# A change to a kernel

A Trainium2 kernel in raw Bass. Each change is traced through the code before it is run; then its result is given, and at the end why.

## The inputs

From the reference program:

~~~python
D_MODEL = 1024
BATCH = 1
SEQ = 256
DEPTH = 2
N_EVEN = (DEPTH + 1) // 2
N_ODD = DEPTH // 2
CONV_WIDTH = 4
NORM_EPS = 1e-6
LRU_WIDTH = D_MODEL
LRU_BLOCKS = 16
LRU_BLOCK = LRU_WIDTH // LRU_BLOCKS
LRU_C = 8.0
SSD_WIDTH = D_MODEL
SSD_HEAD_DIM = 64
SSD_HEADS = SSD_WIDTH // SSD_HEAD_DIM
SSD_GROUPS = 2
SSD_STATE = 128
SSD_CHUNK = 128
SSD_CONV_CH = SSD_WIDTH + 2 * SSD_GROUPS * SSD_STATE
REC_IN = 2 * LRU_WIDTH + SSD_WIDTH + SSD_CONV_CH + SSD_HEADS
REC_OUT = LRU_WIDTH + SSD_WIDTH
ATT_HEADS = 16
ATT_HEAD_DIM = D_MODEL // ATT_HEADS
ATT_WIDTH = ATT_HEADS * ATT_HEAD_DIM
ROPE_DIM = ATT_HEAD_DIM // 4
ROPE_THETA = 500000.0
DILATED_PATTERNS = ((128, 1), (512, 4), (2048, 16))
FFN_HIDDEN = -(-8 * D_MODEL // (3 * 256)) * 256
CHUNK = 64
Q_BLOCK = 128
MLA_HEADS = 8
MLA_Q_LORA = 512
MLA_KV_LORA = 256
MLA_NOPE = 128
MLA_ROPE = 64
MLA_V = 128
MLA_WIDTH = MLA_HEADS * MLA_V
ROPE_BASE = 10000.0
RWKV_HEAD = 64
RWKV_HEADS = D_MODEL // RWKV_HEAD
GLA_HEADS = 4
def setup_inputs(seed=0):
    out = dict(first_inputs(seed))
    for name, value in second_inputs(seed + 1).items():
        if name != "x":
            out[name + "_2"] = value
    return out
def setup_inputs(seed=0):
    import zlib
    import numpy as np
    out = dict(_drawn_inputs(seed))
    spreads = {}
    factors = {'lru_b_r': 8.0,
     'lru_b_i': 8.0,
     'att_norm': 3.026,
     'att_q_norm': 5.515,
     'att_k_norm': 5.918,
     'norm_post_2': 3.047,
     'rwkv_k_a_2': 4.559,
     'rwkv_r_k_2': 4.173}
    for name, (base, spread) in spreads.items():
        noise = np.random.default_rng([zlib.crc32(name.encode()), seed]).standard_normal(out[name].shape)
        drawn = base * np.exp(spread * noise) if base else spread * noise
        out[name] = jnp.asarray(drawn.astype(out[name].dtype))
    for name, factor in factors.items():
        out[name] = (out[name] * factor).astype(out[name].dtype)
    return out
~~~

## The kernel

This version passes the check below. Parts that the changes do not touch are left out, as marked.

~~~python
from contextlib import ExitStack
import numpy as np
import concourse.bass as bass
from concourse import mybir
F32 = mybir.dt.float32
F32R = mybir.dt.float32r
I32 = mybir.dt.int32
ALU = mybir.AluOpType
ACT = mybir.ActivationFunctionType
AX = mybir.AxisListType.X
P = 128
T = 256
TT = T // P
D = 1024
DK = D // P
# ... lines 16 to 19 left out
CH = 64
CAUSAL = P + T
# ... lines 22 to 48 left out
    chunks = np.where(k // CH <= q // CH, 0.0, 1e30)
# ... lines 50 to 70 left out
    at, n = {}, 0
    for name, a in parts.items():
        at[name] = (n, n + a.shape[1])
# ... lines 74 to 85 left out
    at, pack, row = {}, 0, 0
# ... lines 87 to 89 left out
        at[name] = (pack, row, n)
# ... lines 91 to 103 left out
        self.sem, self.counts = sem, {}
    def due(self, eng, n=1):
        k = self.counts[id(eng)] = self.counts.get(id(eng), 0) + n
        return k
# ... lines 108 to 117 left out
def program(nc, A, out, stop=None):
    with ExitStack() as ctx:
        def sem(name):
            return Count(ctx.enter_context(nc.semaphore(name)))
        def flat(x):
            return x.rearrange("p a b -> p (a b)")
# ... lines 124 to 131 left out
        X_SHIFT, H_SHIFT, HIDDEN_SHIFT = (16, 16), (16, 16), (48, 48)
# ... lines 133 to 136 left out
        def buf(*shape):
            n = int(np.prod(shape))
            at = place[0]
            place[0] += n
            assert place[0] <= AR, ("the arena is too small", place[0])
            v = common[:, at:at + n] if at < COMMON else arena[:, at - COMMON:at - COMMON + n]
            if len(shape) == 2:
                v = v.rearrange("p (a b) -> p a b", a=shape[0])
            if len(shape) == 3:
                v = v.rearrange("p (a b c) -> p a b c", a=shape[0], b=shape[1])
            return v
# ... lines 148 to 154 left out
        def rounded(*shape, at=None):
            n = int(np.prod(shape))
            if at is None:
                at = aligned()
                place[0] += n
            assert COMMON <= at and at + n <= AR, ("the arena is too small", at)
            views_made[0] += 1
            with ExitStack() as room:
                if at > COMMON:
                    room.enter_context(nc.sbuf_tensor(f"below_{views_made[0]}", [P, at - COMMON], F32))
                v = room.enter_context(nc.sbuf_tensor(f"rounded_{views_made[0]}", [P, n], F32R))
            return shaped(v[:, :], shape)
# ... lines 167 to 177 left out
        def const(name):
            return cst[:, CONST_AT[name][0]:CONST_AT[name][1]]
        ident, ones, ones64, half, tri = (const(n) for n in ("ident", "ones", "ones64", "half", "tri"))
        cols = buf(PACKS * P)
        def col(name, i=0, n=1):
            name, _, l = name.partition("/")
            pack, row, rows = VEC_AT[name]
            at = pack * P + row + i + (int(l) * (rows // 2) if l else 0)
            return cols[:, at:at + n]
# ... lines 187 to 246 left out
        MX, SM = [buf(TT) for _ in range(2)], [buf(TT) for _ in range(4)]
# ... lines 248 to 256 left out
        lent = place[0]
# ... lines 258 to 260 left out
        UNIT_RAW, UNIT_LOW = zip(*[in_place(UNIT) for _ in range(RAWS)])
        assert place[0] == base + WHOLE
        M, M_LOW = in_place(DK, T)
        GT = buf(DK, T)
        XOUT = flat(M).rearrange("p (t d) -> p t d", t=TT)
        GPRE, GPOST = ([m[:, n * 8:n * 8 + 8] for m in MODS] for n in (1, 2))
        WL, GL = buf(T + 1), buf(T)
# ... lines 268 to 272 left out
        QN, KN, ZM, OM, SQM = (buf(DK, T) for _ in range(5))
        ROTM = OM[:, 0:4]
        VM = buf(TT, D)
        at_scores = place[0]
        MSC, MPR, MPT = ([buf(CAUSAL) for _ in range(n)] for n in (2, 3, 2))
        MMX, MSM = [buf(TT) for _ in range(2)], [buf(TT) for _ in range(3)]
# ... lines 279 to 295 left out
        OG_HIGH = rounded(DK, T)
        place[0] = second_base
        raw = [buf(DK, T + 1) for _ in range(3)]
        R_LOW = rounded(DK, T, at=aligned() + DK * T)
        KQ, KR_, BDF = buf(2, DK, T), buf(DK, T), buf(DK, T)
        KKDD, R = KQ[:, 0], KQ[:, 1]
        AA, SW, CC = BDF, KKDD, raw[2][:, :, 1:]
# ... lines 303 to 310 stand in the diff
        ST = [buf(DK, CH) for _ in range(2 * TT)]
        at_products = place[0]
# ... lines 313 to 315 left out
        place[0] = max(after_products, after_preparation)
        AN = [None, buf(16, CH)]
        ECEND = buf(DK, 4)
        KAI, KEPT = buf(8), buf(24)
        assert place[0] <= AR
        place[0] = after_preparation
        R_HIGH = rounded(DK, T)
# ... lines 323 to 337 left out
        KKD, V_, BONUS = (x[:, :, 0:T] for x in raw)
        KFACTOR = flat(W2).rearrange("p (a b) -> p a b", a=DK)
# ... lines 340 to 348 left out
        taken = [sem("half_taken_a"), sem("half_taken_b")]
# ... lines 350 to 354 left out
        vector_step, scalar_step = sem("vector_step_done"), sem("scalar_step_done")
# ... lines 356 to 377 left out
        decays = sem("decays")
        fronts_zeroed = sem("fronts_zeroed")
# ... lines 380 to 385 left out
        head_rms = sem("head_rms")
        head_squares = sem("head_squares")
        heads_out = sem("heads_out")
# ... lines 389 to 398 left out
        lora_gates = sem("lora_gates")
        lora_mixed = sem("lora_mixed")
        lora_ready = sem("lora_ready")
# ... lines 402 to 419 left out
        rms_ready = sem("rms_ready")
        rows_landed = sem("rows_landed")
# ... lines 422 to 427 stand in the diff
        act_squares, squares_added = sem("act_squares"), sem("squares_added")
        ssd_conv_done = sem("ssd_conv_done")
# ... lines 430 to 487 left out
        def halves(s, job):
            return (job.at + job.n + 1 - s) // 2
# ... lines 490 to 500 left out
            def through(self, more=0):
                return self.first + self.units - 1 + more
# ... lines 503 to 522 left out
        def multiply_units(job, units=None, pieces=None, after=None):
            units = list(range(job.units) if units is None else units)
            if pieces:
                first_units_by_pieces(job, *pieces)
                units = units[2:]
            for i in units:
                multiply_unit(job, i)
                if after:
                    after(i)
# ... lines 532 to 592 left out
        def high_act(through):
            while high_by_act[0] and high_by_act[0][0] <= through:
                high_parts(act, lambda to, frm: act.activation(to, frm, ACT.Copy), high_by_act[0].pop(0), unit_high_s)
        def split_v(through):
            while split_left[0] and split_left[0][0] <= through:
                u = split_left[0].pop(0)
                done = unit_high if job_of[u].high == "vector" else unit_high_s
                if done is unit_high:
                    high_parts(dve, dve.tensor_copy, u, unit_high)
                dve.wait_ge(done.sem, done.due(dve))
                raw = raw_view(job_of[u], u, UNIT_RAW)
                dve.tensor_tensor(raw_view(job_of[u], u, UNIT_LOW), raw, high_view(job_of[u], u).bitcast(F32), ALU.subtract)\
                   .then_inc(unit_low.sem, 1)
        def take_units(eng, job, step, before=None, only=None):
            for i in range(job.n) if only is None else only:
                if before:
                    before(i)
                s = (job.at + i) % 2
                eng.wait_ge(unit_used.sem, job.done(i))
                step(i, psum[s].rearrange("p (a b) -> p a b", a=2), taken[s].sem, (job.at + i) // 2)
        def high_before(job, more):
            return lambda i: high_act(job.done(i) - 1 + more)
        def split_before(job, more):
            return lambda i: split_v(job.done(i) - 1 + more)
# ... lines 617 to 622 left out
        def two(dst, i, lo=0, n=T):
            if isinstance(i, int):
                return dst[:, 2 * i:2 * i + 2, lo:lo + n]
            return dst[:, bass.ds(i * 2, 2), lo:lo + n]
# ... lines 627 to 630 left out
        def keep(dst, func, lo=0):
            return lambda i, bank, done, rounds: act.activation(two(dst, i, lo), bank, func).then_inc(done, 1)
        def keep_tokens(dst):
            return lambda i, bank, done, rounds: act.activation(tokens(dst, i), bank, ACT.Copy).then_inc(done, 1)
        def add_to_x(i, bank, done, rounds):
            dve.tensor_tensor(two(X, i), bank, two(X, i), ALU.add).then_inc(done, 1)
# ... lines 637 to 763 left out
        def softplus_v(x, a, b, c, dst, meanwhile=None):
# ... lines 765 to 834 left out
        def second_jobs(l):
# ... lines 836 to 838 left out
            ukv = A["mla_w_ukv_2"][l].rearrange("(k p) (h c) -> p k h c", p=P, c=256)
# ... lines 840 to 842 left out
            def proj(name, n, high=None, at=0):
                return Stream(n, 2 * n, HX if high else H, columns(w, IN_AT[name] + at * COLS), high=high)
            def merge(name, rhs, high=None):
                return Stream(4, 8, rhs, columns(A[name][l], 0), high=high)
# ... lines 847 to 852 left out
            def head_loads(v, kt, heads, lo, c):
                return lambda i, slot: [(slot[:, k, :].rearrange("p (h c) -> p h c", h=heads),
                                         v[:, k, i * heads:(i + 1) * heads, lo:lo + c]) for k in range(kt)]
            QX, KX = (CQ_HIGH, CQ_LOW), (CKV_HIGH, CKV_LOW)
            return {
                "cq": proj("cq", 2, "vector"), "ckv": proj("ckv", 1, "vector"),
# ... lines 859 to 861 left out
                "mz": proj("mz", 4, "vector"), "ga": proj("ga", 4, "vector"),
                "uqn": Stream(4, 4, QX, head_loads(uq, 4, 2, 0, 128), kt=4, width=COLS, high="vector", per=4),
# ... lines 864 to 871 stand in the diff
                "ro": merge("rwkv_w_o_2", (R_HIGH, R_LOW), "scalar"),
                "gv": Stream(4, 8, HX, gv_loads, kt=4, width=COLS, high="vector", by_token=True),
                "gz": proj("gz", 4, "vector"), "gc": proj("gc", 4, "scalar"),
                "go": merge("gla_w_o_2", (OG_HIGH, OG_LOW), "scalar"),
                "out": merge("w_out_2", (M_HIGH, M_LOW), "scalar"),
            }
        second = [second_jobs(l) for l in range(2)]
        at = 0
# ... lines 880 to 883 left out
        at, job_of = 0, []
# ... lines 885 to 893 left out
        def native_pieces_pe(job, ks, ready):
            s, rounds = job.at % 2, job.at // 2
            for k in ks:
                if k == 0:
                    for i in range(2):
                        pe.wait_ge(unit_landed[(job.first + i) % RAWS].sem, landed_units(job.first + i))
                    pe.wait_ge(taken[s].sem, rounds)
                pe.wait_ge(ready.sem, ready.due(pe))
                for i in range(2):
                    last = pe.matmul(psum[s][:, i * T:i * T + T], raw_view(job, job.first + i, UNIT_RAW)[:, k, :], job.rhs[:, k, :],
                                     start=(i, k) == (0, 0), stop=k == job.kt - 1, skip_group_check=True)
                    if k == job.kt - 1:
                        last.then_inc(unit_used.sem, 1)
        def attend_pe(heads, score, value, turned, taken, meanwhile):
            for i in range(heads + 4):
# ... lines 909 to 912 left out
                if 3 <= i < heads + 3:
# ... lines 914 to 916 left out
                if i >= 4:
                    pe.wait_ge(probs_turned.sem, probs_turned.due(pe))
                    bank, free, done = taken.fill()
                    pe.wait_ge(free.sem, free.due(pe))
                    pt = turned[1][(i - 4) % 2]
# ... lines 922 to 928 stand in the diff
                    dve.wait_ge(full.sem, full.due(dve))
                    dve.scalar_tensor_tensor(sc[i % 2], bank[:, 0:CAUSAL], -scale, mask, ALU.mult, ALU.add)\
                       .then_inc(free.sem, 1)
                    dve.wait_ge(free.sem, free.due(dve))
                    for t in range(TT):
                        sig = scores_ready if t else vector_step
                        dve.tensor_reduce(mx[i % 2][:, t:t + 1], sc[i % 2][:, ROWS[t]], axis=AX, op=ALU.min)\
                           .then_inc(sig.sem, 1)
                        dve.wait_ge(sig.sem, sig.due(dve))
                if 1 <= i <= heads:
                    dve.wait_ge(probs_ready.sem, probs_ready.due(dve))
                    sums = sm[(i - 1) % 3]
                    dve.reciprocal(sums, sums)\
                       .then_inc(sums_inverted.sem, 1)
                    dve.wait_ge(sums_inverted.sem, sums_inverted.due(dve))
                if i >= 4 and take:
# ... lines 945 to 950 stand in the diff
                for t in range(TT):
                    scaled_rows = pr[i % 3][:, ROWS[t]]
                    gp.tensor_scalar(scaled_rows, scaled_rows, sm[i % 3][:, t:t + 1], None, ALU.mult)\
                      .then_inc(probs_scaled.sem, 1)
        def attend_act(heads, sc, pr, pt, mx, sm, meanwhile):
            for i in range(heads + 4):
                if 3 <= i < heads + 3:
# ... lines 958 to 963 left out
                if i < heads:
                    act.wait_ge(scores_ready.sem, scores_ready.due(act))
                    n = i % 2
                    for t in range(TT):
                        sig = probs_ready if t else scalar_step
                        act.activation(pr[i % 3][:, ROWS[t]], sc[n][:, ROWS[t]], ACT.Exp, bias=mx[n][:, t:t + 1],
                            scale=-1.0, accum_out=sm[i % 3][:, t:t + 1])\
# ... lines 971 to 974 left out
        def pair_scores_of_heads_pe(p):
            pair = [vbanks.fill() for _ in range(2)]
# ... lines 977 to 1016 left out
        def attend_pairs_v():
# ... lines 1018 to 1033 left out
            def take(p):
# ... lines 1035 to 1039 left out
                dve.nop().then_inc(heads_out.sem, 1)
# ... lines 1041 to 1057 left out
        def attend_pairs_act():
            def exponentials(h):
                act.wait_ge(scores_ready.sem, scores_ready.due(act))
                for t in range(TT):
                    sig = probs_ready if t else scalar_step
                    act.activation(PR[h % 4][:, ROWS[t]], SC[h % 2][:, ROWS[t]], ACT.Exp, bias=MX[h % 2][:, t:t + 1],
                        scale=-1.0, accum_out=SM[h % 4][:, t:t + 1])\
# ... lines 1065 to 1305 left out
        def mla_pe(j, l):
# ... lines 1307 to 1314 left out
            pe.matmul(bank[:, 0:T], const("mla_rot"), KR[:, 0, :], start=True, stop=True).then_inc(done, 1)
# ... lines 1316 to 1323 left out
            for k in range(0, 4, 2):
                bank, free, done = vbanks.fill()
                pe.wait_ge(free.sem, free.due(pe))
                pe.matmul(bank, const("mla_rot"), flat(QR[:, k:k + 2, :]), start=True, stop=True).then_inc(done, 1)
# ... lines 1328 to 1331 left out
            def score(h, bank):
                for t in range(TT):
                    here = slice(t * P, t * P + P)
# ... lines 1335 to 1337 left out
            def meanwhile(i):
                if i == 1:
                    multiply_units(j["ukv"], range(1, 2))
                if i == 3:
                    for s in range(2):
                        pe.wait_ge(taken[s].sem, (j["ukv"].at + 2 + 1 - s) // 2)
# ... lines 1344 to 1356 stand in the diff
                pe.wait_ge(free.sem, free.due(pe))
            return [bank for bank, _, _ in pair], [done for _, _, done in pair]
        feat = [slice(e * CH, e * CH + CH) for e in range(2)]
        def tile_of(x, t):
            return x[:, :, t * P:t * P + P]
        def lower_scores_pe(t):
            kkd, bd = tile_of(KKDD, t), tile_of(BDF, t)
# ... lines 1364 to 1559 left out
        def lora_pair_pe(k):
            bank, done = fill_both(abanks)
            for n in range(2):
                for e in range(2):
                    last = pe.matmul(bank[e][:, n * T:n * T + T], flat(W2)[feat[e], (k + n) * P:(k + n) * P + P], WL[feat[e], 1:], start=True, stop=True)
                    if n:
# ... lines 1566 to 1582 stand in the diff
            multiply_units(j["gb0"])
            pe.wait_ge(tile_operands.sem, tile_operands.due(pe))
            chunk_tiles_pe(j)
# ... lines 1586 to 1866 left out
        def ssd_decays_v(t, through=None):
# ... lines 1868 to 2091 left out
        def scaled_halves_v(job, dst, more, only):
            def step(i, bank, done, rounds):
                dve.tensor_tensor(two(dst, i), bank, over(STAT[:, 0, :], 2, T), ALU.mult).then_inc(done, 1)
            take_units(dve, job, step, split_before(job, more), only)
            for s in range(2):
                dve.wait_ge(taken[s].sem, (job.at + only[-1] + 2 - s) // 2)
        def norm_heads_v(x, gain):
            dve.wait_ge(head_rms.sem, head_rms.due(dve))
# ... lines 2100 to 2185 left out
        def merge_v(job, tmp, more, after=None):
            def step(i, bank, done, rounds):
# ... lines 2188 to 2191 left out
                dve.tensor_tensor(two(M, i), two(M, i), tile, ALU.add).then_inc(merged.sem, 1)
# ... lines 2193 to 2196 left out
        def mix_lora_v(j, l):
            dve.wait_ge(taken[0].sem, halves(0, j["gl"]))
            dve.wait_ge(taken[1].sem, halves(1, j["gl"]))
            before = SQR[:, 0, :]
            dve.tensor_tensor(before, WL[:, 0:T], WL[:, 1:T + 1], ALU.subtract)\
               .then_inc(vector_step.sem, 1)
            dve.wait_ge(vector_step.sem, vector_step.due(dve))
            dve.scalar_tensor_tensor(before, before, col(f"rwkv_mu_2/{l}", 24), WL[:, 1:T + 1], ALU.mult, ALU.add)\
               .then_inc(vector_step.sem, 1)
            dve.wait_ge(vector_step.sem, vector_step.due(dve))
            dve.tensor_copy(WL[:, 1:T + 1], before)\
               .then_inc(lora_mixed.sem, 1)
            dve.wait_ge(lora_mixed.sem, lora_mixed.due(dve))
        def mla_v(j, l):
            n2 = lambda n: f"{n}_2/{l}"
# ... lines 2212 to 2233 left out
            for x, nt in ((KR, 1), (QR, 4)):
# ... lines 2235 to 2255 left out
                if x is KR:
# ... lines 2257 to 2261 left out
            dve.wait_ge(taken[1].sem, halves(1, j["mz"]))
            def take(h, bank, free):
                dve.tensor_tensor(OM[:, h, :], bank, ZM[:, h, :], ALU.mult)\
# ... lines 2265 to 2276 stand in the diff
            dve.wait_ge(sig.sem, sig.due(dve))
        KAPPA = float(np.exp(np.float64(-0.5)))
        def keep_v(dst, bank, free):
# ... lines 2280 to 2283 left out
        def level_v(t, n, half):
            for e in range(2):
                bank, full, free = vbanks.empty()
                dve.wait_ge(full.sem, full.due(dve))
                dve.copy_predicated(IU[t][:, half * 4:half * 4 + 4, e, 0, :], over(const(f"level{n}"), 4, CH).bitcast(I32),
# ... lines 2289 to 2297 left out
        def first_level_v(t, half):
            for e in range(2):
                bank, full, free = vbanks.empty()
                dve.wait_ge(full.sem, full.due(dve))
                mask = const("level0_upto").rearrange("p (x c) -> p x c", x=2).unsqueeze(1).to_broadcast([P, 4, 2, CH]).bitcast(I32)
# ... lines 2303 to 2312 left out
        def later_scores_v(t, half):
            for e in range(2):
                bank, full, free = vbanks.empty()
                dve.wait_ge(full.sem, full.due(dve))
                mask = const("before_upto").rearrange("p (x c) -> p x c", x=2).unsqueeze(1).to_broadcast([P, 4, 2, CH])
# ... lines 2318 to 2333 left out
        def first_inverse_values_v():
            early, late = slice(0, CH), slice(CH, P)
            pair = [vbanks.empty() for _ in range(2)]
# ... lines 2337 to 2353 left out
        def state_values_v(c):
            rows = slice(c * CH, c * CH + CH)
            for e in range(2):
                bank, full, free = vbanks.empty()
                dve.wait_ge(full.sem, full.due(dve))
                heads = slice(e * DK, e * DK + DK)
# ... lines 2360 to 2375 left out
        def tile_out_v(t):
            pair = [vbanks.empty() for _ in range(2)]
# ... lines 2378 to 2398 left out
        def norm_rows_v():
            dve.wait_ge(head_rms.sem, head_rms.due(dve))
# ... lines 2401 to 2424 left out
        def chunk_tiles_v(j):
# ... lines 2426 to 2439 left out
            dve.tensor_tensor(HX[1], H, HX[0].bitcast(F32), ALU.subtract)\
# ... lines 2441 to 2445 left out
            state_values_v(1)
            split_v(j["gq"].first)
# ... lines 2448 to 2500 stand in the diff
                dve.tensor_scalar(flat(SQR[:, k:k + 2, :]), bank, 1e-24, None, ALU.max)\
# ... lines 2502 to 2507 stand in the diff
            add_before_v(R, raw[1], receptance_mixed)
            split_v(j["v"].first + 3)
            dve.tensor_tensor(RK, R, KR_, ALU.mult)\
               .then_inc(vector_step.sem, 1)
            dve.wait_ge(vector_step.sem, vector_step.due(dve))
            split_v(j["v"].first + 4)
            dve.tensor_tensor(RK, RK, along(col(n2("rwkv_r_k"), 0, 8), DK, T), ALU.mult)\
# ... lines 2515 to 2552 stand in the diff
            dve.wait_ge(vector_step.sem, vector_step.due(dve))
            dve.memset(flat(ST[0]), 0.0)\
# ... lines 2555 to 2588 left out
        def gate_in_v(j, l):
            n2 = lambda n: f"{n}_2/{l}"
# ... lines 2591 to 2616 left out
        def gla_v(j, l):
            n2 = lambda n: f"{n}_2/{l}"
# ... lines 2619 to 2698 left out
        def layer_scales_v(l):
            n2 = lambda n: f"{n}_2/{l}"
# ... lines 2701 to 2772 left out
        def take_in_act():
            logarithms_act()
            act.dma_start(cst[:, 0:FIRST_CONST], A["const"][:, 0:FIRST_CONST]).then_inc(first_constants.sem, 16)
# ... lines 2776 to 2778 left out
        def load_rows_and_constants():
# ... lines 2780 to 2786 left out
            sp.dma_start(cst[:, FIRST_CONST:], A["const"][:, FIRST_CONST:]).then_inc(later_constants.sem, 16)
# ... lines 2788 to 2807 left out
        def keep_and_tap(raw, dst, w, b, half=0):
            def step(i, bank, done, rounds):
                i += half
                act.activation(two(raw, i, 3), bank, ACT.Copy).then_inc(done, 1)
# ... lines 2812 to 2946 left out
        def head_scales_act(through=None):
# ... lines 2948 to 2955 left out
            act.activation(flat(RS), flat(RS), ACT.Exp, scale=-0.5)\
               .then_inc(head_rms.sem, 1)
            act.wait_ge(head_rms.sem, head_rms.due(act))
# ... lines 2959 to 3001 left out
        def mla_act(j, l):
# ... lines 3003 to 3020 left out
            take_units(act, j["ga"], keep(GT, ACT.Sigmoid), high_before(j["ga"], 2))
            take_units(act, j["uqn"], keep(QN, ACT.Copy), high_before(j["uqn"], 2))
            take_units(act, j["uqr"], keep(QR, ACT.Copy), high_before(j["uqr"], 2))
            take_units(act, j["ukn"], keep(KN, ACT.Copy), high_before(j["ukn"], 2))
# ... lines 3025 to 3042 stand in the diff
                for gate, name, (bank, full, free) in zip((SW, AA), ("rwkv_w0", "rwkv_a0"), pair):
                    act.wait_ge(full.sem, full.due(act))
                    for n in range(2):
                        last = act.activation(gate[:, k + n, :], bank[:, n * T:n * T + T], ACT.Sigmoid, bias=col(n2(name), k + n))
                    last.then_inc(free.sem, 1)
                    act.wait_ge(free.sem, free.due(act))
                act.nop().then_inc(lora_gates.sem, 1)
            def keep_shares(ahead, here, mu):
                def step(i, bank, done, rounds):
                    for n in (2 * i, 2 * i + 1):
                        act.activation(ahead[:, n, 1:], bank[:, n % 2, :], ACT.Copy, scale=col(n2("rwkv_mu"), mu + n))
                        last = act.activation(here[:, n, :], bank[:, n % 2, :], ACT.Copy, scale=KEPT[:, mu + n:mu + n + 1])
# ... lines 3055 to 3074 stand in the diff
            act.activation(E1, CC, ACT.Exp, scale=-KAPPA)\
               .then_inc(scalar_step.sem, 1)
# ... lines 3077 to 3106 stand in the diff
            take_units(act, j["v"], keep_v_, only=range(2, 3))
            for k in range(0, DK, 2):
# ... lines 3109 to 3114 left out
            high_act(j["gb0"].first + 1)
            take_units(act, j["v"], keep_v_, only=range(3, 4))
            high_act(j["gb0"].first + 2)
            act.wait_ge(taken[0].sem, halves(0, j["mo"]))
            act.wait_ge(taken[1].sem, halves(1, j["mo"]))
# ... lines 3120 to 3192 left out
            act.activation(ROW_RSTD, ROW_RSTD, ACT.Exp, scale=-0.5)\
               .then_inc(head_rms.sem, 1)
            act.wait_ge(head_rms.sem, head_rms.due(act))
# ... lines 3196 to 3204 left out
        def gla_act(j, l):
# ... lines 3206 to 3232 left out
            act.activation(EL, flat(GC).rearrange("p (c t) -> p c t", t=CH)[:, :, CH - 1], ACT.Exp,
                scale=1.0 / 16)\
# ... lines 3235 to 3284 left out
        def _(_a):
# ... lines 3286 to 3293 left out
            for l in range(2):
# ... lines 3295 to 3305 left out
                def square_and_scale(i, bank, done, rounds):
                    act.activation(two(SQM, i), bank, ACT.Square).then_inc(act_squares.sem, 1)
# ... lines 3308 to 3405 left out
~~~

## The check

Each version is built for the chip and then run in the instruction-level simulator with its race detector on. The run must end, and the outputs must be finite and agree with the reference within bounds. A version can fail by a data race, a semaphore race, a deadlock, NaN or inf, wrong values, a read of memory that it has not written, or a refusal by the build. The simulator fills memory that was never written with NaN and refuses most reads of bytes that still belong to an earlier tile.

## Change 1, to the kernel above

~~~diff
--- before.py
+++ after.py
@@ -303,8 +303,11 @@
         tile_base = place[0]
         heads_of = lambda x: x.rearrange("p (h c) -> p h c", h=16)
         W2 = buf(16, P)
-        E1, E2, SQR = buf(DK, T), buf(DK, T), buf(DK, T)
+        SQR, E2, E1 = buf(DK, T), buf(DK, T), buf(DK, T)
         after_preparation = place[0]
+        om_at = after_preparation - DK * T
+        om_at += (lent + X_SHIFT[0] - om_at) % 64
+        OM_HIGH, OM_LOW = (rounded(DK, T, at=om_at + n * DK * T) for n in range(2))
         place[0] = tile_base
         INV_UB = [buf(2, 16, CH) for _ in range(TT)]
         KV_UV = [buf(2, 16, CH), flat(raw[0])[:, 0:2 * 16 * CH].rearrange("p (x h c) -> p x h c", x=2, h=16)]
@@ -422,6 +425,7 @@
         scores_ready = sem("scores_ready")
         rows_out, rows_squared, rows_summed = sem("rows_out"), sem("rows_squared"), sem("rows_summed")
         receptance_mixed = sem("receptance_mixed")
+        heads_high, heads_split = sem("heads_high"), sem("heads_split")
         rows_normed, rows_turned = sem("rows_normed"), sem("rows_turned")
         second_begins = sem("second_begins")
         squares_ready = sem("squares_ready")
@@ -864,8 +868,7 @@
                 "uqr": Stream(2, 2, QX, head_loads(uq, 4, 4, 128, 64), kt=4, width=COLS, high="vector", per=4),
                 "ukn": Stream(4, 2, KX, head_loads(ukv, 2, 4, 0, 128), kt=2, width=2 * COLS, high="vector", per=2),
                 "ukv": Stream(4, 2, KX, head_loads(ukv, 2, 4, 128, 128), kt=2, width=2 * COLS, high="vector", per=2, by_token=True),
-                "mo": merge("mla_w_o_2", OM),
-                "k": proj("k", 4, "scalar"), "r": proj("r", 4, "scalar"), "v": proj("v", 4, "scalar"),
+                "k": proj("k", 4, "scalar"), "mo": merge("mla_w_o_2", (OM_HIGH, OM_LOW), "scalar"), "r": proj("r", 4, "scalar"), "v": proj("v", 4, "scalar"),
                 "gb0": proj("gb", 2, "scalar"), "gb1": proj("gb", 1, at=2), "gb2": proj("gb", 1, at=3),
                 "rz0": proj("rz", 2), "rz1": proj("rz", 1, "scalar", at=2), "rz2": proj("rz", 1, "scalar", at=3),
                 "gq": proj("gq", 2, "scalar"), "gk": proj("gk", 2, "scalar"),
@@ -922,7 +925,7 @@
                     pe.matmul(bank[:, 0:T], value(i - 4, 0), pt[:, 0:T], start=True, stop=False)
                     pe.matmul(bank[:, P:T], value(i - 4, 1), pt[:, T:CAUSAL], start=False, stop=True).then_inc(done, 1)
                 meanwhile(i)
-        def attend_v(heads, scale, mask, sc, mx, sm, take):
+        def attend_v(heads, scale, mask, sc, mx, sm, take, meanwhile):
             for i in range(heads + 4):
                 if i < heads:
                     bank, full, free = vbanks.empty()
@@ -945,6 +948,7 @@
                     bank, full, free = vbanks.empty()
                     dve.wait_ge(full.sem, full.due(dve))
                     take(i - 4, bank[:, 0:T], free)
+                meanwhile(i)
         def attend_g(heads, pr, sm):
             for i in range(heads):
                 gp.wait_ge(sums_inverted.sem, sums_inverted.due(gp))
@@ -1344,13 +1348,9 @@
                 if i == 7:
                     pe.wait_ge(taken[0].sem, halves(0, j["ukv"]))
                     pe.wait_ge(taken[1].sem, halves(1, j["ukv"]))
-                if i == 9:
-                    native_pieces_pe(j["mo"], range(4), heads_out)
-                if i == 10:
-                    native_pieces_pe(j["mo"], range(4, 6), heads_out)
+                if i in (9, 10):
+                    multiply_units(j["k"], range(i - 9, i - 8))
             attend_pe(8, score, lambda h, s: VM[:, s, h * P:h * P + P], (MPR, MPT), vbanks, meanwhile)
-            native_pieces_pe(j["mo"], range(6, 8), heads_out)
-            multiply_units(j["mo"], range(2, 8))
         def fill_both(banks):
             pair = [banks.fill() for _ in range(2)]
             for _, free, _ in pair:
@@ -1566,17 +1566,19 @@
                         last.then_inc(done[e], 1)
         def rwkv_pe(j):
             pe.wait_ge(layer_raw.sem, layer_raw.due(pe, DK))
-            multiply_units(j["k"], range(1))
+            multiply_units(j["k"], range(2, 5))
             pe.wait_ge(lora_ready.sem, lora_ready.due(pe))
             pe.wait_ge(lora_weights.sem, lora_weights.due(pe, 32))
             lora_pair_pe(0)
-            for i in range(1, 4):
+            for i in range(5, 8):
                 multiply_units(j["k"], range(i, i + 1))
-                lora_pair_pe(2 * i)
-            multiply_units(j["k"], range(4, 8))
-            multiply_units(j["r"], range(6))
+                lora_pair_pe(2 * i - 8)
+            pe.wait_ge(heads_out.sem, heads_out.due(pe, 8))
+            pe.wait_ge(heads_split.sem, heads_split.due(pe, 2))
+            multiply_units(j["mo"])
+            multiply_units(j["r"], range(2))
             head_sums_pe(SQR, DK, vbanks)
-            multiply_units(j["r"], range(6, 8))
+            multiply_units(j["r"], range(2, 8))
             multiply_units(j["v"], range(6))
             head_sums_pe(RK, DK, abanks)
             multiply_units(j["v"], range(6, 8))
@@ -2265,12 +2267,37 @@
                    .then_inc(free.sem, 1)
                 dve.wait_ge(free.sem, free.due(dve))
                 dve.nop().then_inc(heads_out.sem, 1)
-            attend_v(8, 192 ** -0.5, const("chunks"), MSC, MMX, MSM, take)
-            mix_lora_v(j, l)
-            dve.wait_ge(taken[0].sem, halves(0, j["ga"]))
-            dve.wait_ge(taken[1].sem, halves(1, j["ga"]))
+            def meanwhile(i):
+                if i == 8:
+                    begin_delta_v(l)
+                    split_v(j["k"].first)
+                if i == 9:
+                    split_v(j["k"].first + 1)
+                if i == 10:
+                    split_v(j["k"].first + 2)
+                    low_heads_v(slice(0, 6))
+            attend_v(8, 192 ** -0.5, const("chunks"), MSC, MMX, MSM, take, meanwhile)
+            split_v(j["k"].first + 3)
+            low_heads_v(slice(6, 8))
+        def low_heads_v(heads):
+            dve.wait_ge(heads_high.sem, heads_high.due(dve))
+            dve.tensor_tensor(OM_LOW[:, heads, :], OM[:, heads, :], OM_HIGH[:, heads, :].bitcast(F32), ALU.subtract)\
+               .then_inc(heads_split.sem, 1)
+        def begin_delta_v(l):
+            dve.tensor_scalar(KEPT, col(f"rwkv_mu_2/{l}", 0, 24), -1.0, 1.0, ALU.mult, ALU.add)\
+               .then_inc(vector_step.sem, 1)
+            dve.wait_ge(vector_step.sem, vector_step.due(dve))
+            dve.tensor_scalar(KAI, col(f"rwkv_k_a_2/{l}", 0, 8), -1.0, 1.0, ALU.mult, ALU.add)\
+               .then_inc(vector_step.sem, 1)
+            dve.wait_ge(vector_step.sem, vector_step.due(dve))
+            for x in raw:
+                sig = fronts_zeroed if x is raw[2] else vector_step
+                dve.memset(x[:, :, 0:1], 0.0)\
+                   .then_inc(sig.sem, 1)
+                dve.wait_ge(sig.sem, sig.due(dve))
+        def gate_heads_v(j, only):
             take_units(dve, j["mo"], lambda i, bank, done, rounds:
-                  dve.tensor_tensor(two(M, i), bank, two(GT, i), ALU.mult).then_inc(done, 1), split_before(j["mo"], 2))
+                  dve.tensor_tensor(two(M, i), bank, two(GT, i), ALU.mult).then_inc(done, 1), None, only)
         def add_before_v(dst, src, sig):
             dve.tensor_tensor(dst, dst, src[:, :, 0:T], ALU.add)\
                .then_inc(sig.sem, 1)
@@ -2448,53 +2475,50 @@
             tile_out_v(1)
         def rwkv_v(j, l):
             n2 = lambda n: f"{n}_2/{l}"
-            dve.wait_ge(taken[0].sem, halves(0, j["mo"]))
-            dve.wait_ge(taken[1].sem, halves(1, j["mo"]))
-            dve.tensor_scalar(KEPT, col(n2("rwkv_mu"), 0, 24), -1.0, 1.0, ALU.mult, ALU.add)\
-               .then_inc(vector_step.sem, 1)
-            dve.wait_ge(vector_step.sem, vector_step.due(dve))
-            for x in raw:
-                sig = fronts_zeroed if x is raw[2] else vector_step
-                dve.memset(x[:, :, 0:1], 0.0)\
-                   .then_inc(sig.sem, 1)
-                dve.wait_ge(sig.sem, sig.due(dve))
-            dve.tensor_scalar(KAI, col(n2("rwkv_k_a"), 0, 8), -1.0, 1.0, ALU.mult, ALU.add)\
-               .then_inc(vector_step.sem, 1)
-            dve.wait_ge(vector_step.sem, vector_step.due(dve))
-            split_v(j["k"].first + 3)
-            for i in range(4):
-                split_v(j["k"].first + 4 + i)
+            def scans(pair):
                 dve.wait_ge(lora_gates.sem, lora_gates.due(dve))
-                for k in (2 * i, 2 * i + 1):
+                for k in (2 * pair, 2 * pair + 1):
                     dve.tensor_tensor_scan(CC[:, k, :], const("run"), SW[:, k, :], 0.0, ALU.mult, ALU.add)\
                        .then_inc(vector_step.sem, 1)
                     dve.wait_ge(vector_step.sem, vector_step.due(dve))
+            split_v(j["k"].first + 4)
+            mix_lora_v(j, l)
+            split_v(j["k"].first + 6)
+            scans(0)
+            split_v(j["k"].through())
+            scans(1)
+            split_v(j["mo"].first)
+            scans(2)
+            split_v(j["mo"].first + 2)
+            dve.wait_ge(taken[0].sem, halves(0, j["k"]))
+            dve.wait_ge(taken[1].sem, halves(1, j["k"]))
+            add_before_v(KR_, raw[0], vector_step)
+            scans(3)
+            split_v(j["mo"].first + 3)
             dve.tensor_tensor(SW, CC, SW, ALU.subtract)\
                .then_inc(cumulated.sem, 1)
             dve.wait_ge(cumulated.sem, cumulated.due(dve))
-            split_v(j["r"].first)
-            for k in range(DK):
-                dve.tensor_scalar(KFACTOR[:, k, :], AA[:, k, :], col(n2("rwkv_k_a"), k), KAI[:, k:k + 1], ALU.mult, ALU.add)\
-                   .then_inc(vector_step.sem, 1)
-                kfactors = vector_step.due(dve)
-            split_v(j["r"].first + 2)
-            dve.wait_ge(taken[0].sem, halves(0, j["k"]))
-            dve.wait_ge(taken[1].sem, halves(1, j["k"]))
-            add_before_v(KR_, raw[0], vector_step)
-            split_v(j["r"].first + 3)
+            dve.wait_ge(taken[0].sem, halves(0, j["ga"]))
+            dve.wait_ge(taken[1].sem, halves(1, j["ga"]))
+            gate_heads_v(j, range(1))
+            split_v(j["mo"].first + 5)
             dve.tensor_tensor(KKD, KR_, along(col(n2("rwkv_k_k"), 0, 8), DK, T), ALU.mult)\
                .then_inc(vector_step.sem, 1)
             dve.wait_ge(vector_step.sem, vector_step.due(dve))
-            split_v(j["r"].first + 4)
+            gate_heads_v(j, range(1, 2))
+            split_v(j["mo"].through())
             dve.tensor_tensor(SQR, KKD, KKD, ALU.mult)\
                .then_inc(head_squares.sem, 1)
             dve.wait_ge(head_squares.sem, head_squares.due(dve))
-            split_v(j["r"].first + 6)
-            dve.wait_ge(vector_step.sem, kfactors)
+            gate_heads_v(j, range(2, 3))
+            split_v(j["r"].first)
+            dve.wait_ge(lora_gates.sem, lora_gates.due(dve))
             dve.tensor_tensor(KR_, KR_, KFACTOR, ALU.mult)\
                .then_inc(vector_step.sem, 1)
             dve.wait_ge(vector_step.sem, vector_step.due(dve))
-            split_v(j["r"].through())
+            split_v(j["r"].first + 1)
+            gate_heads_v(j, range(3, 4))
+            split_v(j["r"].first + 3)
             for k in range(0, DK, 2):
                 bank, full, free = vbanks.empty()
                 dve.wait_ge(full.sem, full.due(dve))
@@ -2502,6 +2526,20 @@
                    .then_inc(free.sem, 1)
                 dve.wait_ge(free.sem, free.due(dve))
             dve.nop().then_inc(guarded_squares.sem, 1)
+            split_v(j["r"].first + 5)
+            dve.wait_ge(head_rms.sem, head_rms.due(dve))
+            dve.tensor_tensor(KKD, KKD, SQR, ALU.mult)\
+               .then_inc(vector_step.sem, 1)
+            dve.wait_ge(vector_step.sem, vector_step.due(dve))
+            split_v(j["r"].first + 6)
+            dve.tensor_tensor(BDF, KKD, AA, ALU.mult)\
+               .then_inc(vector_step.sem, 1)
+            dve.wait_ge(vector_step.sem, vector_step.due(dve))
+            split_v(j["v"].first + 1)
+            dve.wait_ge(decays.sem, decays.due(dve))
+            dve.scalar_tensor_tensor(KKDD, KKD, -1.0, SW, ALU.mult, ALU.mult)\
+               .then_inc(vector_step.sem, 1)
+            dve.wait_ge(vector_step.sem, vector_step.due(dve))
             split_v(j["v"].first + 2)
             dve.wait_ge(taken[0].sem, halves(0, j["r"]))
             dve.wait_ge(taken[1].sem, halves(1, j["r"]))
@@ -2515,38 +2553,25 @@
                .then_inc(head_squares.sem, 1)
             dve.wait_ge(head_squares.sem, head_squares.due(dve))
             split_v(j["v"].first + 5)
-            dve.wait_ge(head_rms.sem, head_rms.due(dve))
-            dve.tensor_tensor(KKD, KKD, SQR, ALU.mult)\
+            dve.tensor_tensor(BDF, BDF, E2, ALU.mult)\
                .then_inc(vector_step.sem, 1)
             dve.wait_ge(vector_step.sem, vector_step.due(dve))
             split_v(j["v"].first + 6)
-            dve.tensor_tensor(BDF, KKD, AA, ALU.mult)\
+            dve.tensor_tensor(R, R, E1, ALU.mult)\
                .then_inc(vector_step.sem, 1)
             dve.wait_ge(vector_step.sem, vector_step.due(dve))
             split_v(j["v"].through())
-            dve.wait_ge(decays.sem, decays.due(dve))
-            dve.tensor_tensor(R, R, E1, ALU.mult)\
-               .then_inc(vector_step.sem, 1)
-            dve.wait_ge(vector_step.sem, vector_step.due(dve))
-            split_v(j["gb0"].first)
-            dve.scalar_tensor_tensor(KKDD, KKD, -1.0, SW, ALU.mult, ALU.mult)\
-               .then_inc(vector_step.sem, 1)
-            dve.wait_ge(vector_step.sem, vector_step.due(dve))
-            split_v(j["gb0"].first + 1)
-            dve.tensor_tensor(BDF, BDF, E2, ALU.mult)\
+            dve.tensor_tensor(KR_, KR_, E2, ALU.mult)\
+               .then_inc(vector_step.sem, 1)
+            dve.wait_ge(vector_step.sem, vector_step.due(dve))
+            dve.tensor_copy(ECEND, E1.rearrange("p k (c t) -> p k c t", t=CH)[:, :, :, CH - 1])\
                .then_inc(vector_step.sem, 1)
             dve.wait_ge(vector_step.sem, vector_step.due(dve))
             split_v(j["gb0"].first + 2)
-            dve.tensor_tensor(KR_, KR_, E2, ALU.mult)\
-               .then_inc(vector_step.sem, 1)
-            dve.wait_ge(vector_step.sem, vector_step.due(dve))
-            split_v(j["gb0"].through())
-            dve.tensor_copy(ECEND, E1.rearrange("p k (c t) -> p k c t", t=CH)[:, :, :, CH - 1])\
-               .then_inc(vector_step.sem, 1)
-            dve.wait_ge(vector_step.sem, vector_step.due(dve))
             dve.wait_ge(taken[0].sem, halves(0, j["v"]))
             dve.wait_ge(taken[1].sem, halves(1, j["v"]))
             add_before_v(V_, raw[2], vector_step)
+            split_v(j["gb0"].through())
             dve.wait_ge(bonus_sums.sem, bonus_sums.due(dve, 4))
             dve.tensor_tensor(BONUS, RK, V_, ALU.mult)\
                .then_inc(vector_step.sem, 1)
@@ -3025,18 +3050,22 @@
             take_units(act, j["ukv"], keep_tokens(VM), high_before(j["ukv"], 2), only=range(2))
             def meanwhile(i):
                 if i == 2:
-                    take_units(act, j["ukv"], keep_tokens(VM), high_before(j["ukv"], 2), only=range(2, 4))
+                    take_units(act, j["ukv"], keep_tokens(VM), high_before(j["ukv"], 0), only=range(2, 4))
+                if 8 <= i <= 10:
+                    high_act(j["k"].first + i - 8)
+                if i == 10:
+                    high_heads_act(slice(0, 6), 8 + 6)
+            def high_heads_act(heads, n):
+                act.wait_ge(heads_out.sem, heads_out.due(act, n))
+                act.activation(OM_HIGH[:, heads, :], OM[:, heads, :], ACT.Copy)\
+                   .then_inc(heads_high.sem, 1)
             attend_act(8, MSC, MPR, MPT, MMX, MSM, meanwhile)
+            high_act(j["k"].first + 4)
+            high_heads_act(slice(6, 8), 2)
         def rwkv_act(j, l):
             n2 = lambda n: f"{n}_2/{l}"
-            act.wait_ge(taken[j["mo"].at % 2].sem, j["mo"].at // 2 + 1)
             act.dma_start(flat(W2)[0:64, 0:D], A["rwkv_w2_2"][l]).then_inc(lora_weights.sem, 16)
             act.dma_start(flat(W2)[64:128, 0:D], A["rwkv_a2_2"][l]).then_inc(lora_weights.sem, 16)
-            act.wait_ge(lora_mixed.sem, lora_mixed.due(act))
-            act.activation(WL[0:64, 1:], WL[0:64, 1:], ACT.Tanh)\
-               .then_inc(lora_ready.sem, 1)
-            act.wait_ge(lora_ready.sem, lora_ready.due(act))
-            high_act(j["k"].first + 2)
             act.wait_ge(fronts_zeroed.sem, fronts_zeroed.due(act))
             def lora_pair_act(k):
                 pair = [abanks.empty() for _ in range(2)]
@@ -3055,20 +3084,34 @@
                     last.then_inc(done, 1)
                 return step
             keep_k, keep_r, keep_v_ = keep_shares(raw[0], KR_, 8), keep_shares(raw[1], R, 0), keep_shares(raw[2], V_, 16)
-            high_act(j["k"].first + 3)
+            high_act(j["k"].first + 5)
+            take_units(act, j["k"], keep_k, only=range(1))
+            act.wait_ge(heads_split.sem, heads_split.due(act, 2))
+            take_units(act, j["k"], keep_k, only=range(1, 2))
+            act.wait_ge(lora_mixed.sem, lora_mixed.due(act))
+            act.activation(WL[0:64, 1:], WL[0:64, 1:], ACT.Tanh)\
+               .then_inc(lora_ready.sem, 1)
+            act.wait_ge(lora_ready.sem, lora_ready.due(act))
+            high_act(j["k"].first + 6)
             lora_pair_act(0)
-            high_act(j["k"].first + 4)
-            take_units(act, j["k"], keep_k, only=range(1))
+            high_act(j["k"].through())
             lora_pair_act(2)
-            high_act(j["k"].first + 5)
+            take_units(act, j["k"], keep_k, only=range(2, 3))
+            high_act(j["mo"].first)
             lora_pair_act(4)
-            high_act(j["k"].first + 6)
-            take_units(act, j["k"], keep_k, only=range(1, 2))
+            high_act(j["mo"].first + 2)
+            take_units(act, j["k"], keep_k, only=range(3, 4))
             lora_pair_act(6)
-            high_act(j["k"].through())
-            take_units(act, j["k"], keep_k, only=range(2, 3))
-            high_act(j["r"].first + 2)
-            take_units(act, j["k"], keep_k, only=range(3, 4))
+            def key_factors_act(ks):
+                for k in ks:
+                    act.activation(KFACTOR[:, k, :], AA[:, k, :], ACT.Identity, bias=KAI[:, k:k + 1], scale=col(n2("rwkv_k_a"), k))\
+                       .then_inc(scalar_step.sem, 1)
+                act.wait_ge(scalar_step.sem, scalar_step.due(act, len(ks)))
+            high_act(j["mo"].first + 3)
+            key_factors_act(range(4))
+            high_act(j["mo"].first + 4)
+            key_factors_act(range(4, 8))
+            act.nop().then_inc(lora_gates.sem, 1)
             high_act(j["r"].first + 3)
             logarithms_act()
             act.wait_ge(cumulated.sem, cumulated.due(act))
@@ -3077,30 +3120,30 @@
             act.wait_ge(scalar_step.sem, scalar_step.due(act))
             high_act(j["r"].first + 4)
             take_units(act, j["r"], keep_r, only=range(1))
-            high_act(j["r"].first + 6)
-            act.activation(E2, CC, ACT.Exp, scale=KAPPA)\
-               .then_inc(scalar_step.sem, 1)
-            act.wait_ge(scalar_step.sem, scalar_step.due(act))
-            take_units(act, j["r"], keep_r, only=range(1, 2))
-            high_act(j["r"].through())
-            take_units(act, j["r"], keep_r, only=range(2, 3))
-            high_act(j["v"].first + 1)
             act.wait_ge(guarded_squares.sem, guarded_squares.due(act))
             act.activation(flat(SQR), flat(SQR), ACT.Ln)\
                .then_inc(scalar_step.sem, 1)
             act.wait_ge(scalar_step.sem, scalar_step.due(act))
-            high_act(j["v"].first + 2)
-            take_units(act, j["r"], keep_r, only=range(3, 4))
-            high_act(j["v"].first + 3)
+            high_act(j["r"].first + 5)
             act.activation(flat(SQR), flat(SQR), ACT.Exp, scale=-0.5)\
                .then_inc(head_rms.sem, 1)
             act.wait_ge(head_rms.sem, head_rms.due(act))
+            high_act(j["r"].first + 6)
+            take_units(act, j["r"], keep_r, only=range(1, 2))
+            act.activation(E2, CC, ACT.Exp, scale=KAPPA)\
+               .then_inc(scalar_step.sem, 1)
+            act.wait_ge(scalar_step.sem, scalar_step.due(act))
+            high_act(j["r"].through())
+            take_units(act, j["r"], keep_r, only=range(2, 3))
+            high_act(j["v"].first + 1)
+            act.activation(flat(SW), flat(SW), ACT.Exp, scale=-KAPPA)\
+               .then_inc(decays.sem, 1)
+            act.wait_ge(decays.sem, decays.due(act))
+            high_act(j["v"].first + 2)
+            take_units(act, j["r"], keep_r, only=range(3, 4))
             high_act(j["v"].first + 4)
             act.wait_ge(receptance_mixed.sem, receptance_mixed.due(act))
             take_units(act, j["v"], keep_v_, only=range(1))
-            act.activation(flat(SW), flat(SW), ACT.Exp, scale=-KAPPA)\
-               .then_inc(decays.sem, 1)
-            act.wait_ge(decays.sem, decays.due(act))
             high_act(j["v"].first + 6)
             take_units(act, j["v"], keep_v_, only=range(1, 2))
             high_act(j["v"].through())
~~~

### Trace

1. The hunks in diff order.
- Arena: `SQR, E2, E1` swaps SQR and E1. `OM_HIGH, OM_LOW` are laid at `after_preparation - DK * T`, aligned up by at most 63 floats.
- Semaphores: `heads_high` and `heads_split` are new.
- Jobs: `mo` moves behind `k` and becomes a high/low split job whose high parts ACT makes.
- `attend_v` gains `meanwhile`.
- PE: k units 0 and 1 run at i = 9, 10. The native mo pieces go, and mo now runs whole between k and r.
- DVE: `low_heads_v`, `begin_delta_v` and `gate_heads_v` are new, and `rwkv_v` is reordered.
- ACT: OM_HIGH copies are added, KFACTOR moves here from DVE, and Exp/Ln are reordered.

2. Sizes. DK*T = 2048 floats and W2 = 16*128 = 2048. With b = `tile_base`, W2 is [b, b+2048), SQR [b+2048, b+4096), E2 [b+4096, b+6144), E1 [b+6144, b+8192), and `after_preparation` = b+8192. OM_HIGH starts at b+6144+d and OM_LOW at b+8192+d, with d ≤ 63. OM_HIGH therefore covers E1 but not SQR, which explains the swap. OM_LOW ends by b+10303. R_HIGH, rounded from `after_preparation`, occupies nearly the same end, so room is plausible, and `rounded` asserts it.

3. Does OM_LOW cover KAI and KEPT, written earlier at i = 8? INV_UB takes 4096, the KV_UV buffer 2048 and ST 4*512 = 2048, so `at_products` = b+8192. KAI follows `after_products` plus AN[1] (1024) and ECEND (32). It clears OM_LOW when the products occupy about 1055 floats or more. The product allocations are left out. This stays an open risk, with no printed fault.

4. heads_out counts. `dve.nop().then_inc(heads_out.sem, 1)` occurs in the pair attention and again in MLA. The removed PE code waited once per k: 4+2+2 = 8, and the new wait is `heads_out.due(pe, 8)`, the same total. ACT first waits for 8+6 = 14 and then for 2 more, 16 per layer, which fits eight increments in each attention. All printed increments come from DVE.

5. heads_high and heads_split. ACT increments heads_high twice and DVE waits for one each time. DVE increments heads_split twice, and PE and ACT each wait for 2. OM_HIGH 0:6 is copied only after six takes, each followed by a wait on `free` before the nop. PE reads OM_HIGH and OM_LOW after heads_split = 2, which also covers the OM_HIGH copies through heads_high. `bitcast(F32)` on the rounded operand is the form used for HX, and all operands are SBUF.

6. Could the end of attention deadlock? At i = 8 DVE splits k0 after ACT's `high_act(k.first)`. At i = 9 DVE splits k1 and PE multiplies k0. At i = 10 ACT turns the last head first, makes high k2, and then waits for 14. DVE's take(5) happened at its i = 9. DVE at i = 10 splits k2 and waits for heads_high, which ACT supplies. PE at i = 10 does k1 and at i = 11 gives head 7. ACT makes high k4 and then waits for two more heads. DVE splits k3 and makes the low part of 6:8. With a ring of three slots, high k4 needs k1 used, which PE reaches at i = 10. No cycle.

7. The k phase. PE does k2 and k3 in bank 1, and k4 in bank 0 after ACT's take 0. ACT makes high k5 before take 0; a three-slot ring needs k2 used. ACT then waits for heads_split, already supplied. DVE splits k4 and mixes the lora, and ACT runs Tanh, giving `lora_ready`. PE does pair 0, then k5 and pair 2, k6 and pair 4, k7 and pair 6. ACT takes k2 before pair 4 and k3 before pair 6. DVE's `split_v(j["k"].through())` stands before scans(1), ahead of k7. This closes.

8. The mo phase. mo0..3 use the banks freed by k's takes 2 and 3. mo4 and mo5 need `gate_heads_v(j, range(1))`, after `cumulated`. DVE reaches that from scans(3) and split mo3. ACT has made high mo3 and mo4 and the lora gates before it blocks on later units. DVE's subsequent `split_v(mo.first + 5)` is fed by `high_act(j["r"].first + 3)`, which precedes ACT's wait for cumulated. If that call waits for r0 to be used, DVE can still do gates 0 to 2 and split r0, which stand before its fifth wait on lora_gates. No cycle there.

9. Is E1 written while PE reads OM_HIGH? `act.activation(E1, CC, ACT.Exp...)` follows `high_act(j["r"].first + 3)`. That unit is mo.first+11. A high ring or raw ring of at most four slots makes it wait until mo.first+7 has been used. The ring length and its wait are left out. The two-unit lookahead of `high_before(job, 2)` suits three slots. `cumulated` alone would not order it. This is the riskiest access, and printed lines do not show it failing.

10. W2's DMA lost the wait on mo's first take. It overlaps possibly VM or score buffers. ACT has just waited for all heads, so DVE has consumed every value product and PE has finished VM and MPT. KFACTOR overwrites W2 after ACT saw both banks of pair 6 full, so PE has finished reading the weights.

11. `begin_delta_v` zeroes raw fronts while ZM is still needed for heads 5..7. DVE has consumed all eight score banks by i = 8, so QN and KN are dead. raw spans 3*8*257 = 6168 floats from `second_base`. Whether ZM lies inside depends on omitted allocations. ACT waits for heads_split before the second k take, but not the first. That suits OM lying from KR_[2:] on, which would put ZM at least 8728 floats up, beyond raw. This is a placement clue, not proof.

12. KFACTOR data: AA is complete in ACT after each `free` wait, KAI precedes fronts_zeroed, and scalar_step is counted 4 and 4 before the nop. DVE waits lora_gates 4 times in the scans and once more before `KR_ * KFACTOR`. The removed `kfactors` wait is replaced. Identity with pointer scale and bias is ordinary `func(scale * in + bias)`.

13. CC, SW and the rest. E1 and E2 both read CC before v's take writes raw[2]. SW's Exp precedes `decays`, and KKDD, BDF*E2 and R*E1 all follow DVE's wait on it. SQR's Exp precedes head_rms before KKD*SQR, and BDF reads AA after KFACTOR. KKD waits for the vector_step of KR_'s addition, through the scans. V_ shares raw[1], and ACT's `receptance_mixed` wait remains.

14. The removed waits on mo's taken counts: later `halves(0, j["r"])` and `halves(1, j["r"])` on DVE exceed mo's counts and cover the M writes. ACT still waits for `halves(0, j["mo"])` and `halves(1, j["mo"])` after the v takes. The ga wait stands before the first gate. Bank reuse orders the DVE and ACT increments of each `taken`.

15. Weighing: no certain fault was found. The riskiest access is E1 over OM_HIGH, closed by `high_act(j["r"].first + 3)` if the rings have at most four slots. A race there, or OM_LOW over KAI/KEPT, would be the way to fail. The forecast is a pass.

Verdict before the run: it passes the check (chance of passing: 70 in 100).

### Result

The version deadlocked.

~~~text
DeadlockException: Deadlock detected!
simulate(): machine quiescent with 44 timeline(s) still parked — deadlock:
  core 0 I-17621: parked on SemWait { wait: SyncWait { sync_type: semaphore, id: 217, ant_name: Some("heads_high"), wait_mode: sem_ge_imm, wait_value: Some(3), wait_reg: None }, receive_overhead_ns: 7 }
  core 0 I-20653: parked on SemWait { wait: SyncWait { sync_type: semaphore, id: 178, ant_name: Some("heads_out"), wait_mode: sem_ge_imm, wait_value: Some(30), wait_reg: None }, receive_overhead_ns: 8 }
  core 0 I-21620: parked on SemWait { wait: SyncWait { sync_type: semaphore, id: 223, ant_name: Some("act_squares"), wait_mode: sem_ge_imm, wait_value: Some(30), wait_reg: None }, receive_overhead_ns: 35 }
  core 0 I-22339: parked on SemWait { wait: SyncWait { sync_type: semaphore, id: 116, ant_name: Some("unit_used"), wait_mode: sem_ge_imm, wait_value: Some(263), wait_reg: None }, receive_overhead_ns: 0 }
  core 0 I-9875: parked on SemWait { wait: SyncWait { sync_type: semaphore, id: 115, ant_name: Some("unit_low"), wait_mode: sem_ge_imm, wait_value: Some(239), wait_reg: None }, receive_overhead_ns: 29 }
[cut]
~~~

## Trying a fix

The DVE waits for `heads_high` 3: its first `low_heads_v` at l = 1. ACT's wait for `heads_out` 30 holds that copy back. ACT's total is 14 + 2 from l = 0, then 14 again from `8 + 6`. The DVE calls `low_heads_v(slice(0, 6))` at i = 10, after `take(6)`, so seven heads of this layer are already counted. Eight more from a second pair attention would make 31 and release ACT. The pair attention therefore likely runs once: 16 increments by the end of l = 0, 23 here, 24 at most. Step 4's 16 per layer is wrong; the line is the change's `high_heads_act(slice(0, 6), 8 + 6)`. Its 8 belongs to the first layer only. The later wait for 2 is right. The list is cut.

~~~diff
--- before.py
+++ after.py
@@ -3055,5 +3055,5 @@
                     high_act(j["k"].first + i - 8)
                 if i == 10:
-                    high_heads_act(slice(0, 6), 8 + 6)
+                    high_heads_act(slice(0, 6), 6 if l else 8 + 6)
             def high_heads_act(heads, n):
                 act.wait_ge(heads_out.sem, heads_out.due(act, n))
~~~

ACT's waits become 14, 16, 22 and 24. At i = 10 of the second layer 23 increments are there, so the wait for 22 passes, and `take(7)` supplies 24. Six heads are still counted before the copy of OM reads them. The first layer ran through the same order without a report, which speaks for the rest. What remains is a fault in the second layer from another phase of the banks or rings, or wrong values at the end. Chance of passing: 85 in 100.

The patched version passed the check.

The run confirms that the first wait's total in the second layer was the fault, and that nothing behind it fails the check; the patched version was not run on a chip. The patch cures it: ACT still waits for the six heads it copies, and no overlap or part of the change is given up. That the pair attention runs once remains an inference about left-out lines, marked "likely" in the try.

## Why change 1 failed

`due` accumulates per engine, so a one-time surplus belongs in one wait only. The removed MLA waits were PE's, 4 + 2 + 2 = 8 in every layer, and carried no such surplus; the printed lines of that version hold no wait of ACT on `heads_out`.

A chip would hang too (not run). The Trainium skill's page on debugging hangs lists an unsatisfiable semaphore wait as a cause.

The trace in hindsight. The forecast was wrong at step 4. It says ACT reaches "16 per layer, which fits eight increments in each attention". This assumes one pair attention before every MLA layer, and no line was quoted for it.

Printed code pointed the other way. `attend_pairs_act()` and `attend_pairs_v()` take no `l`, while `mla_act(j, l)` and `mla_v(j, l)` do. The constants give `N_EVEN` and `N_ODD` as 1 each, yet `for l in range(2)` and `second_jobs(l) for l in range(2)` give two second-part layers.

Step 6 inherits the error. "ACT supplies" `heads_high` holds at l = 0 only, and "No cycle" tested circular waits without testing the total in the second layer. Step 7 inherits it too: `heads_split` is "already supplied" at l = 0 only, because DVE makes it after `heads_high`, so its "This closes" also holds there only. The pairing of waits and increments in step 5 is true as written.

The placements that steps 3 and 9 left open, OM_LOW over KAI and KEPT and E1 over OM_HIGH, are the same in the patched version, whose check reported neither a race nor wrong values. Step 15's conditional closing of the E1 risk was never proved there. Step 15 also named only a race or the KAI/KEPT overlap as the way to fail, and the failure was neither.

To carry over. When a change adds a cumulative wait such as `due(act, 8 + 6)` inside a function that runs once per layer, write out its target for every layer and compare it with the increments that can be made without first passing that wait. Count separately the increments that do not recur in every layer.
